# A change to a kernel

A Trainium2 kernel in raw Bass. Each change is traced through the code before it is run; then its result is given, and at the end why.

## The inputs

From the reference program:

~~~python
D_MODEL = 1024
BATCH = 1
SEQ = 256
DEPTH = 2
D_FF = 2816
N_NORMS = 6
EPS = 1e-6
HEAD_DIM = 64
CONV_CH = 512
CONV_K = 31
SWA_HQ = 8
SWA_HKV = 2
SWA_G = SWA_HQ // SWA_HKV
WINDOW = 128
BLK = 128
FOX_H = 16
AB_IN = 2 * CONV_CH + SWA_HQ * HEAD_DIM + 2 * SWA_HKV * HEAD_DIM
AB_OUT = CONV_CH + SWA_HQ * HEAD_DIM
FOX_IN = 3 * FOX_H * HEAD_DIM + FOX_H
FOX_OUT = FOX_H * HEAD_DIM
NEG = -1e30
CHUNK = 64
N_A_LAYERS = DEPTH // 2
N_B_LAYERS = DEPTH - N_A_LAYERS
A_HEADS = 8
A_DQK = D_MODEL // 16
A_DV = D_MODEL // 8
A_QK = A_HEADS * A_DQK
A_V = A_HEADS * A_DV
A_IN = 2 * A_QK + 2 * A_V + 2 * A_HEADS
B_HEADS = 16
B_DH = D_MODEL // B_HEADS
B_DIM = B_HEADS * B_DH
LEFT_CHUNKS = 8
BAND = (LEFT_CHUNKS + 1) * CHUNK
MAX_REL = 256
N_REL = 2 * MAX_REL + 1
D_FF_2 = -(-8 * D_MODEL // (3 * 256)) * 256
NEG_INIT = -1e30
_drawn_inputs = setup_inputs
def setup_inputs(seed=0):
    out = dict(first_inputs(seed))
    for name, value in second_inputs(seed + 1).items():
        if name != "x":
            out[name + "_2"] = value
    return out
def setup_inputs(seed=0):
    import zlib
    import numpy as np
    out = dict(_drawn_inputs(seed))
    spreads = {}
    factors = {'a_g_head_2': 4.106, 'b_rel_bias_2': 8.0, 'kv_norm_g_2': 5.711}
    for name, (base, spread) in spreads.items():
        noise = np.random.default_rng([zlib.crc32(name.encode()), seed]).standard_normal(out[name].shape)
        drawn = base * np.exp(spread * noise) if base else spread * noise
        out[name] = __import__('jax').numpy.asarray(drawn.astype(out[name].dtype))
    for name, factor in factors.items():
        out[name] = (out[name] * factor).astype(out[name].dtype)
    return out
~~~

## The kernel

This version passes the check below. Parts that the changes do not touch are left out, as marked.

~~~python
import itertools
from contextlib import ExitStack
import concourse.bass as bass
from concourse import mybir
F32 = mybir.dt.float32
F32R = mybir.dt.float32r
BF16 = mybir.dt.bfloat16
ALU = mybir.AluOpType
ACT = mybir.ActivationFunctionType
AX_X = mybir.AxisListType.X
P = 128
S = 256
T = S // P
D = 1024
KB = D // P
FF = 2816
FC = 256
NC = FF // FC
PIECE = 2048
RING = 3
CH = 512
CB = CH // P
TAPS = 31
# ... lines 24 to 47 left out
N_ONES = 5
PHASES = 4
TURNS = 8
PE_CB = 3
def plan():
    steps, piece = [], 0
    def add(kind, n_pieces=0, **more):
        nonlocal piece
        steps.append(dict(kind=kind, piece=piece, n=n_pieces, **more))
# ... lines 57 to 126 left out
    for r, s in enumerate([x for x in steps if x.get("defer")]):
        at = steps.index(s) + 1
# ... lines 129 to 146 left out
def program(nc, A, out):
    steps, n_pieces = plan()
# ... lines 149 to 152 left out
    with ExitStack() as ctx:
        def sb(name, shape, dt=F32):
            return ctx.enter_context(nc.sbuf_tensor(name, shape, dt))
        def sem(name):
            return ctx.enter_context(nc.semaphore(name))
        raw = [sb(f"raw{i}", [P, PIECE]) for i in range(RING)]
        w_hi = [sb(f"w_hi{i}", [P, PIECE], F32R) for i in range(RING)]
        w_lo = [sb(f"w_lo{i}", [P, PIECE], F32R) for i in range(RING)]
# ... lines 161 to 183 left out
        ones = sb("ones", [P, P])
# ... lines 185 to 199 left out
        vt = sb("vt", [P, T, D])
# ... lines 201 to 211 left out
        conv_stand = [v.rearrange("p (g n) -> p g n", n=32) for v in (vt[:, 0, :], vt[:, 1, :], junk[:, :])]
# ... lines 213 to 244 left out
        rmass = sb("rmass", [P, 48, T])
        hs_ms = sb("hs_ms", [P, T, 8])
# ... lines 247 to 252 stand in the diff
        def half_cols(v, t, half):
            return v[:, t, half * 512:(half + 1) * 512]
        raw_landed = [sem(f"raw_landed{i}") for i in range(RING)]
# ... lines 256 to 262 stand in the diff
        zw_landed = sem("zw_landed")
        og_landed = sem("og_landed")
        consts_made = sem("consts_made")
# ... lines 266 to 273 left out
        xt_hi_made = sem("xt_hi_made")
        xt_lo_made = sem("xt_lo_made")
        gu_tile0 = sem("gu_tile0")
# ... lines 277 to 337 left out
        def ffn_weights(s):
            i = s["index"]
            if s["block"] == 1:
                return [A[n][i // 2, i % 2] for n in ("ffn_w_gate", "ffn_w_up", "ffn_w_down")]
            return [A[n][i - 4] for n in ("ffn_w_gate_2", "ffn_w_up_2", "ffn_w_down_2")]
        IN_W = {SWA: A["ab_w_in"][0], FOX: A["fox_w_in"][0], MLSTM: A["a_w_in_2"][0]}
        OUT_W = {SWA: A["ab_w_out"][0], FOX: A["fox_w_out"][0], MLSTM: A["a_w_out_2"][0],
                 REL: A["b_w_o_2"][0]}
        IN_COL = {(SWA, "a"): 0, (SWA, "q"): 2 * CH, (SWA, "kv"): 3 * CH,
                  (FOX, "q"): 0, (FOX, "k"): D, (FOX, "v"): 2 * D, (FOX, "z"): 3 * D,
                  (MLSTM, "q"): 0, (MLSTM, "k"): 512, (MLSTM, "v"): 1024, (MLSTM, "o"): 2048,
                  (MLSTM, "z"): 3072, (REL, "k"): 0, (REL, "v"): D, (REL, "q"): 0}
        def proj_source(s):
# ... lines 351 to 353 left out
            part, at = what[0], int(what[1])
            w = (A["w_kv_2"] if part in "kv" else A["b_w_q_2"][0]) if m == REL else IN_W[m]
            return w, IN_COL[m, part] + (256 if part == "a" else 512) * at
        def next_splits(make):
# ... lines 358 to 360 left out
                    make(state[0])
                    state[0] += 1
            def skip_to(p):
# ... lines 364 to 370 stand in the diff
            return (n // 2) ^ (s["mixer"] == SWA)
        def evacuated(n):
            chunks = [x["scaled"] for x in steps if x["kind"] == "proj"][:n]
# ... lines 374 to 386 left out
        n_z_ln = []
        def group_place(s, g):
            if s["kind"] == "mix":
# ... lines 390 to 395 stand in the diff
        def _(sp):
            def piece(p, pairs, more=0):
                slot = p % RING
                if p >= RING or not isinstance(more, int):
                    sp.wait_ge(lo_made, p - RING + 1 + more)
                for dst, src in pairs(raw[slot]):
                    sp.dma_start(dst, src).then_inc(raw_landed[slot], 16)
            def gate_up(wg, wu, c, half):
                def pairs(r):
                    v = r[:, :].rearrange("p (k n) -> p k n", k=4)
                    return [(v[:, :, 0:FC], rows(wg, half * 512, 4, c * FC, FC)),
                            (v[:, :, FC:2 * FC], rows(wu, half * 512, 4, c * FC, FC))]
                return pairs
            def down(wd, c):
                def pairs(r):
                    v = r[:, :].rearrange("p (k n) -> p k n", k=2)
                    return [(v[:, k, :], wd[bass.ds(c * FC + k * P, P), :]) for k in range(2)]
# ... lines 413 to 429 left out
                    return [(v[:, 4 * k:4 * k + 4, :], rows(w, 512 * k, 4, c0, 256)) for k in range(2)]
                return pairs
            for s in steps:
# ... lines 433 to 441 stand in the diff
                        piece(q + 1, gate_up(wg, wu, c, 1), more)
                        piece(q + 2, down(wd, c - 1), more)
                    chunk(1, p + 2)
                    with sp.Fori(2, NC) as c:
                        chunk(c, p + 5, 3 * (c - 2))
                    piece(p + 3 * NC - 1, down(wd, NC - 1))
                elif s["kind"] == "proj" and s["n"]:
# ... lines 449 to 451 left out
                    elif s["what"][0] == "a":
                        for half in range(2):
                            piece(p + half, gate_up(w[:, 0:CH], w[:, CH:2 * CH], int(s["what"][1]), half))
# ... lines 455 to 463 left out
                elif s["kind"] == "final":
                    for t in range(T):
                        sp.wait_ge(xn_made, 4 * n_pre + 2 * t + 2)
                        sp.dma_start(out[0, t * P:(t + 1) * P, :], xn[:, t, :]).then_inc(stored, 16)
            sp.wait_ge(stored, 16 * T)
        @block.gpsimd
        def _(pool):
            def spread(v, n=P):
                return v.partition_broadcast(n)
            def gate_columns(m):
                pool.dma_start(zw[:, :, 0:16], rows(IN_W[m], 0, KB, IN_COL[m, "z"], 16)).then_inc(zw_landed, 16)
                bias = A["fox_b_f"][0] if m == FOX else A["a_b_gate_2"][0]
                pool.dma_start(z_bias[:, :], spread(bias)).then_inc(zw_landed, 16)
            n_const = 0
            def const(ins):
                nonlocal n_const
                n_const += 1
                ins.then_inc(consts_made, 1)
            def select(m, pattern, base, mult, fill, op=ALU.not_equal):
                pool.wait_ge(consts_made, n_const)
# ... lines 484 to 486 left out
            select(ident[:, :], [[-1, P]], 0, 1, 1.0)
            const(nc.gpsimd.memset(epst[:, :], EPS))
# ... lines 489 to 495 stand in the diff
                    else:
                        pool.wait_ge(xn_made, 4 * (last["at"] + 1))
                name, *at = s["g"]
                v = A[name]
                for i in at:
                    v = v[i]
                pool.dma_start(gain[u % 2][:, :], spread(v)).then_inc(gain_landed[u % 2], 16)
            def weigh(m):
                piece = [s["piece"] for s in steps if s["kind"] == "mix" and s["mixer"] == m][0] + 1
                raw_piece, hi_piece, lo_piece = (v[piece % RING] for v in (raw, w_hi, w_lo))
                for u in range(PAIRS[m]):
                    h, pr = 2 * (PAIR0[m] + u), prob[u % 3]
                    pool.wait_ge(rmass_made, RMASS0[m] + u + 1)
                    for q in range(T):
                        cols = slice(P * q, P * q + P * (q + 1))
# ... lines 511 to 514 left out
                    if 2 <= u < 6:
                        part = slice(512 * (u - 2), 512 * (u - 1))
                        pool.wait_ge(hi_made, piece + 1)
                        pool.wait_ge(lo_made, piece)
                        ins = nc.gpsimd.tensor_tensor(lo_piece[:, part], raw_piece[:, part],
# ... lines 520 to 526 stand in the diff
            select(upper[:, :], [[1, P]], 0, -1, 0.0, ALU.is_ge)
            const(nc.gpsimd.memset(ident_b[:, :], 0.0))
            select(ident_b[:, :], [[-1, P]], 0, 1, 1.0)
            const(nc.gpsimd.memset(causal_b[:, :], 0.0))
            select(causal_b[:, :].rearrange("p (g n) -> p g n", g=3)[:, 0:3:2, :], [[0, 2], [-1, P]], 0, 1, NEG, ALU.is_ge)
            for cols, base in ((slice(0, P), 0), (slice(P, 3 * P), P)):
                const(nc.gpsimd.iota(dist[:, cols], pattern=[[-1, cols.stop - cols.start]], base=base,
                                     channel_multiplier=1, allow_small_or_imprecise_dtypes=True))
            for h in range(8):
                pool.wait_ge(consts_made, n_const)
# ... lines 537 to 547 left out
            gain_load(1)
            pool.dma_start(conv_rows[0:TAPS, :], A["conv_w"][0]).then_inc(small_landed, 16)
            for n, name in enumerate(("conv_b", "conv_ln_g", "conv_ln_b")):
                pool.dma_start(conv_rows[TAPS + n:TAPS + n + 1, :], A[name]).then_inc(small_landed, 16)
            pool.dma_start(sinks[:, :], spread(A["swa_sinks"][0])).then_inc(small_landed, 16)
            pool.wait_ge(consts_made, N_CONST)
            late = A["conv_w"][0][:, (CB - PE_CB) * P:CH]
# ... lines 555 to 560 left out
            for u, s in enumerate(gained):
                if u + 2 < len(gained):
                    ahead = gained[u + 2]
                    if ahead.get("loads") == MLSTM:
# ... lines 565 to 567 left out
                        pool.wait_ge(x_added, 4 * ahead["post"]["at"])
                        pool.dma_start(og_gain, spread(A["a_g_head_2"][0])).then_inc(og_landed, 16)
                    if ahead.get("loads") == REL:
                        pool.wait_ge(hs_made, T * HEADS[MLSTM])
                        table = A["b_rel_bias_2"]
# ... lines 573 to 576 left out
                    gain_load(u + 2)
# ... lines 578 to 581 left out
                    if s["kind"] == "pre" and s["to_swa"]:
                        for pad in (slice(0, TAPS - 1), slice(S + TAPS - PHASES, S + TAPS - 1)):
# ... lines 584 to 586 left out
                        for c in range(4):
                            for n in range(PHASES):
                                at = TAPS - 1 - n
                                pool.dma_start(a_phases[32 * n:32 * n + 32, :, c, at:at + S],
                                               a_late[32 * c:32 * c + 32, :, :]).then_inc(conv_spread, 16)
        @block.scalar
        def _(act):
# ... lines 594 to 601 left out
            def hi(p, more=0, more_landed=0):
                slot = p % RING
                act.wait_ge(raw_landed[slot], landed(p) + more_landed)
                if p >= RING or not isinstance(more, int):
# ... lines 606 to 611 stand in the diff
                linked()
                nc.scalar.activation(dst, ln, ACT.Exp, scale=-0.5).then_inc(made, 1)
            def post_square(s, t):
# ... lines 615 to 618 left out
                else:
                    act.wait_ge(piece_used, s["piece"])
# ... lines 621 to 623 left out
                link(nc.scalar.activation(junk[:, :].rearrange("p (b n) -> p b n", b=2), y_bank(t),
                                          ACT.Square, scale=D ** -0.5 / s["scale"],
                                          accum_out=pssq[:, t:t + 1]))
                eps = epst if s["scale"] == 1.0 else eps4t
                root(pssq[:, t:t + 1], plnv[:, t:t + 1], prstd[:, t:t + 1], eps[:, 0:1], prstd_made)
            def pre_square(s, t):
# ... lines 630 to 636 stand in the diff
                root(ssq[:, t:t + 1], lnv[:, t:t + 1], rstd[:, t:t + 1], epst[:, 0:1], rstd_made)
            def turn(s, *groups):
                for g in groups:
                    t, half, bank = group_place(s, g)
                    if s["kind"] == "again":
                        act.wait_ge(piece_used, s["piece"] - 1 + half)
                    act.wait_ge(turned, 4 * s["turn"] + g + 1)
                    nc.scalar.copy(xt_hi[:, 4 * half:4 * half + 4, t * P:(t + 1) * P],
                                   ps[:, bank, :].rearrange("p (k n) -> p k n", k=4)).then_inc(xt_hi_made, 1)
            def norms(s):
                p, post = s["piece"], s["post"]
                if s["kind"] == "final":
                    for t in range(T):
                        post_square(post, t)
                    for t in range(T):
                        pre_square(s, t)
                else:
                    if post:
                        post_square(post, 0)
                        hi_upto(p + 1)
                        turn(s, 0)
# ... lines 658 to 668 stand in the diff
                        nc.scalar.preload_act_table_set(SILU_TABLES)
            def ffn(s):
                f, p = s["index"], s["piece"]
                def hidden_hi(src, dst):
                    nc.scalar.copy(dst[:, :, :], src).then_inc(ht_hi_made, 1)
                def chunk_(c, odd, more=0, more_landed=0, pieces=True, copy=False):
                    if copy:
                        act.wait_ge(piece_used, p + 4 + more)
                        nc.scalar.copy(gu_part, ps[:, GU_LOOP:GU_LOOP + 4, S:2 * S]).then_inc(gu_copied, 1)
# ... lines 678 to 686 left out
                for t, used in enumerate(((gu_tile0, f + 1), (piece_used, p + 2))):
                    act.wait_ge(*used)
                    act.wait_ge(rstd_made, T * s["stat"] + t + 1)
                    nc.scalar.activation(sg[:, t, :], ps[:, GU_BANKS[0][t], 0:FC], ACT.Silu,
# ... lines 691 to 694 left out
                nc.scalar.copy(r_row[:, :], ps[:, R_BANK, 0:S]).then_inc(r_row_made, 1)
# ... lines 696 to 699 left out
                with act.Fori(2, NC - 1, 2) as c:
                    chunk_(c, 0, 3 * (c - 1), 32 * (c - 1), copy=True)
                    chunk_(c + 1, 1, 3 * c, 32 * c, copy=True)
# ... lines 703 to 705 left out
                hi_skip(end)
                hi_upto(end)
            def proj(s):
# ... lines 709 to 730 left out
                if s.get("spread"):
                    act.wait_ge(r_row_turned, s["r"] + 1)
                    nc.scalar.copy(r_row[:, :], ps[:, b0 + 2, 0:S]).then_inc(r_row_made, 1)
# ... lines 734 to 737 left out
                if s["n"]:
                    act.wait_ge(piece_used, last + 1)
                if s.get("first") and s.get("defer"):
                    act.wait_ge(rstd_made, T * (s["stat"] + 1))
                if form == "token":
                    at = 512 * int(what[1])
# ... lines 744 to 749 left out
                elif form == "gates":
                    act.wait_ge(gates_made, GATES[m] + 1)
                    linked()
                    nc.scalar.copy(z_rows, ps[:, Z_BANK, 0:S]).then_inc(z_rows_made, 1)
# ... lines 754 to 771 left out
            def proj_swa(s):
                what, b0, last = s["what"], half_of(s), s["piece"] + s["n"] - 1
                if s["form"] == "glu":
# ... lines 775 to 782 left out
                    else:
                        act.wait_ge(r_row_turned, s["r"] + 1)
                        nc.scalar.copy(r_row[:, :], ps[:, b0 + 2, 0:S]).then_inc(r_row_made, 1)
                        act.wait_ge(a_turned, 1)
                        nc.scalar.copy(a_late[:, 0, :], ps[:, 3, 0:S]).then_inc(a_late_made, 1)
                        hi_upto(last + RING - 1)
                    act.wait_ge(piece_used, last + 1)
# ... lines 790 to 798 left out
                elif what == "q0":
# ... lines 800 to 803 left out
                    act.wait_ge(piece_used, last + 1)
# ... lines 805 to 811 left out
                else:
                    act.wait_ge(piece_used, last + 1)
# ... lines 814 to 837 left out
            def turned_probs(m, u):
                act.wait_ge(prob_turned, PAIR0[m] + u + 1)
                nc.scalar.copy(prob_t[u % 2][:, :, :], ps[:, 4:6, 0:3 * P]).then_inc(prob_t_made, 1)
            def values_hi(m, u):
                act.wait_ge(o_made, PAIR0[m] + u + 1)
                nc.scalar.copy(xt_hi[:, O_BLOCK[m] + u, :], ps[:, o_bank(m, u), 0:S]).then_inc(o_hi_made, 1)
# ... lines 844 to 868 left out
            def mix_swa(s):
# ... lines 870 to 892 left out
                for g, two in enumerate(twos):
# ... lines 894 to 899 left out
                    nc.scalar.copy(xt_hi[:, two, :], a_sq[:, two, :]).then_inc(conv_hi, 1)
                nc.scalar.preload_act_table_set(TABLES)
                hi_upto(p + RING)
            def pair_squares(u):
# ... lines 904 to 909 left out
                for e in range(2):
                    for t in range(T):
                        part, j = 2 * (2 * (u % 2) + e) + t, 2 * u + e
                        ins = nc.scalar.activation(junk[:, part * P:(part + 1) * P],
# ... lines 914 to 917 left out
                if u % 2:
                    act.wait_ge(hs_sq, u + 1)
                    four = slice(2 * u - 2, 2 * u + 2)
                    link(nc.scalar.activation(hs_ms[:, :, four], hs_ms[:, :, four], ACT.Ln, bias=epst[:, 0:1],
                                              scale=1.0 / P))
                    linked()
                    nc.scalar.activation(hs_r[:, :, four], hs_ms[:, :, four], ACT.Exp, scale=-0.5)\
# ... lines 925 to 934 stand in the diff
                    norms(s)
                elif k == "again":
                    hi_upto(s["piece"] + RING - 1)
# ... lines 938 to 951 left out
        def _(dve):
# ... lines 953 to 960 left out
            def lo(p, more=0):
                slot = p % RING
                dve.wait_ge(hi_made, p + 1 + more)
# ... lines 964 to 972 stand in the diff
                if s["g"] is None:
                    if t == 0:
                        dve.wait_ge(y_tile0, s["y"] + 1)
                    else:
                        dve.wait_ge(piece_used, s["piece"])
# ... lines 978 to 980 left out
                g = use_gain(s)
                nc.vector.scalar_tensor_tensor(out=half_cols(xn, t, half), in0=y, scalar=prstd[:, t:t + 1],
                                               in1=g[:, half * 512:(half + 1) * 512],
                                               op0=ALU.mult, op1=ALU.mult).then_inc(normed_y, 1)
# ... lines 985 to 996 stand in the diff
                    dve.wait_ge(rstd_made, T * (s["stat"] + 1) - (T - 1 - t if s["kind"] != "again" else 0))
                    ins = nc.vector.scalar_tensor_tensor(
                        out=half_cols(xn, t, half), in0=half_cols(x, t, half), scalar=rstd[:, t:t + 1],
# ... lines 1000 to 1007 left out
            def turn(s, *groups):
                for g in groups:
                    t, half, bank = group_place(s, g)
                    dve.wait_ge(xt_hi_made, 4 * s["turn"] + g + 1)
                    place = (slice(None), slice(4 * half, 4 * half + 4), slice(t * P, (t + 1) * P))
                    nc.vector.tensor_tensor(xt_lo[place], ps[:, bank, :].rearrange("p (k n) -> p k n", k=4),
                                            xt_hi[place].bitcast(F32), ALU.subtract).then_inc(xt_lo_made, 1)
            def norms(s):
                p, post = s["piece"], s["post"]
                if s["kind"] == "final":
                    for t in range(T):
                        post_tile(post, t)
# ... lines 1020 to 1022 left out
                def both(t, half):
                    if post:
                        post_half(post, t, half)
# ... lines 1026 to 1033 stand in the diff
                turn(s, 2, 3)
                lo_upto(p + RING - 1)
                if s.get("again"):
                    dve.wait_ge(turned, 4 * (s["turn"] + 1))
# ... lines 1038 to 1044 left out
            def ffn(s):
                f, p = s["index"], s["piece"]
                def hidden_lo(src, odd):
                    nc.vector.tensor_tensor(ht_lo[odd][:, :, :], src, ht_hi[odd][:, :, :].bitcast(F32),
                                            ALU.subtract).then_inc(ht_lo_made, 1)
                r_wide = r_by(2)
                def chunk_(c, odd, more=0, pieces=True, banks=None):
                    wide = lambda bank: ps[:, bank, :].rearrange("p (k n) -> p k n", k=2)
                    used = p + 4 + more if pieces else p + 3 * NC - 2
                    dve.wait_ge(piece_used, used)
                    if banks:
                        nc.vector.tensor_tensor(sg[:, :, :], wide(banks[0]), r_wide, ALU.mult)\
                            .then_inc(gate_scaled, 1)
                        dve.wait_ge(ht_lo_made, NC * f + c)
                        nc.vector.tensor_tensor(hid[:, :, :], wide(banks[1]), r_wide, ALU.mult)\
                            .then_inc(up_scaled, 1)
                    else:
                        summed = 2 * (NC - 3) * f + 2 * (c - 2)
                        dve.wait_ge(gu_copied, (NC - 3) * f + c - 1)
                        for n, dst in enumerate((sg, hid)):
                            if n == 1:
                                dve.wait_ge(ht_lo_made, NC * f + c)
                            two = slice(GU_LOOP + 2 * n, GU_LOOP + 2 * n + 2)
# ... lines 1068 to 1120 left out
            def proj_swa(s):
                what, b0, last = s["what"], half_of(s), s["piece"] + s["n"] - 1
                if s["form"] == "glu":
# ... lines 1124 to 1139 left out
                    if g == 0:
                        dve.wait_ge(consts_made, N_CONST)
# ... lines 1142 to 1157 left out
                else:
                    dve.wait_ge(piece_used, last + 1)
                    nc.vector.tensor_tensor(kt[:, 0, :], ps[:, b0, 0:S], r_row[:, :], ALU.mult)\
                        .then_inc(proj_scaled, 1)
            def proj(s):
# ... lines 1163 to 1186 left out
                if s["scaled"]:
                    lo_upto(last + (1 if what == EARLY.get(m) or decays else RING - 1))
                    blocks, at = ps[:, half_of(s):half_of(s) + 4, 0:S], 4 * int(what[1])
                    dve.wait_ge(piece_used, last + 1)
# ... lines 1191 to 1199 left out
                if form == "gates":
# ... lines 1201 to 1230 left out
                    for sign in range(2):
                        for part in range(1, 3):
                            at = 24 * sign + 8 * part
# ... lines 1234 to 1259 left out
                if what in ("o0", "o1"):
                    dve.wait_ge(*evacuated(s["chunk"] + 1))
                    at = 512 * int(what[1])
                    part = o_gate[:, :, at:at + 512]
# ... lines 1264 to 1303 left out
            def values_lo(m, u):
                dve.wait_ge(o_hi_made, O_PAIR0[m] + u + 1)
                kb = O_BLOCK[m] + u
                nc.vector.tensor_tensor(xt_lo[:, kb, :], ps[:, o_bank(m, u), 0:S], xt_hi[:, kb, :].bitcast(F32),
                                        ALU.subtract).then_inc(o_lo_made, 1)
# ... lines 1309 to 1318 left out
            def mix(s):
# ... lines 1320 to 1344 left out
                else:
                    values_lo(m, U - 2)
                    values_lo(m, U - 1)
                    dve.wait_ge(lo_made, p + 2)
# ... lines 1349 to 1373 left out
            def conv_block(b):
                dve.wait_ge(conv_summed, b + 1)
                at = CB - PE_CB + b
# ... lines 1377 to 1434 left out
            def conv_end():
                for g, two in enumerate(twos):
                    dve.wait_ge(conv_hi, g + 1)
                    nc.vector.tensor_tensor(xt_lo[:, two, :], a_sq[:, two, :], xt_hi[:, two, :].bitcast(F32),
                                            ALU.subtract).then_inc(conv_lo, 1)
            def row_masks():
                dve.wait_ge(consts_made, 2)
# ... lines 1442 to 1454 left out
            for s in steps:
                k = s["kind"]
                if k in ("pre", "final"):
                    if k == "pre" and s["stat"] == 1:
                        dve.wait_ge(consts_made, N_CONST)
# ... lines 1460 to 1479 left out
        def _(pe):
# ... lines 1481 to 1494 left out
            def split(p, more=0):
                pe.wait_ge(lo_made, p + 1 + more)
            def x_blocks(kb, t):
                place = (slice(None), kb, slice(t * P, (t + 1) * P))
                return xt_hi[place], xt_lo[place]
            def turn(s, *groups):
                for g in groups:
                    t, half, bank = group_place(s, g)
                    if s["kind"] == "mix":
                        pe.wait_ge(hs_gated, g + 1)
                    else:
                        pe.wait_ge(xn_made, 4 * s["at"] + g + 1)
                    for k in range(4):
                        c0 = (4 * half + k) * P
                        ins = nc.tensor.transpose(ps[:, bank, k * P:(k + 1) * P], xn[:, t, c0:c0 + P],
                                                  ident[:, :])
                    ins.then_inc(turned, 1)
# ... lines 1512 to 1537 left out
            def first_product(s, banks, tile0):
                p, pre = s["piece"], steps[steps.index(s) - 1]
                turn_at = 4 * s["after_turn"]
                def blocks(t, half, part, low=False, start=False, stop=False):
                    w = (w_lo if low else w_hi)[(p + half) % RING]
                    for k in range(4):
                        ins = nc.tensor.matmul(ps[:, banks[t], :], x_blocks(4 * half + k, t)[part],
                                               w[:, 512 * k:512 * (k + 1)], start=start and k == 0,
                                               stop=stop and k == 3)
                    return ins
                for t in range(T):
                    pe.wait_ge(xt_hi_made, turn_at + 2 * t + 1)
                    pe.wait_ge(hi_made, p + 1)
                    blocks(t, 0, 0, start=True)
                    turn(pre, 2 * t + 1)
                    split(p)
                    blocks(t, 0, 0, low=True)
                    pe.wait_ge(xt_lo_made, turn_at + 2 * t + 1)
                    ins = blocks(t, 0, 1)
                    if t == 1:
                        ins.then_inc(piece_used, 1)
                    pe.wait_ge(xt_hi_made, turn_at + 2 * t + 2)
                    pe.wait_ge(hi_made, p + 2)
                    blocks(t, 1, 0)
                    if t == 0:
                        if pre["to_swa"]:
                            conv_weights(1)
                        turn(pre, 2)
                    pe.wait_ge(xt_lo_made, turn_at + 2 * t + 2)
                    blocks(t, 1, 1)
                split(p + 1)
                for t in range(T):
                    ins = blocks(t, 1, 0, low=True, stop=True)
# ... lines 1571 to 1576 stand in the diff
                    ins = nc.tensor.matmul(ps[:, bank, t * P:(t + 1) * P], ones[:, :], r_diag[:, t, :],
                                           start=True, stop=True)
                ins.then_inc(r_row_turned, 1)
            def ffn(s):
                f, p = s["index"], s["piece"]
                def gate_up(q, more=0, banks=None, between=lambda: None):
                    for half in range(2):
                        slot = (q + half) % RING
                        if banks:
                            split(q + half, more)
                        else:
                            pe.wait_ge(hi_made, q + half + 1 + more)
                        for k in range(4):
                            kb = 4 * half + k
                            col = [slice(512 * k + b * P, 512 * k + (b + 1) * P) for b in range(4)]
                            if banks:
                                ins = threes([(ps[:, banks[b // 2], (b % 2) * S:(b % 2 + 1) * S],
                                               xt_hi[:, kb, :], xt_lo[:, kb, :], w_hi[slot][:, col[b]],
                                               w_lo[slot][:, col[b]], (kb, b % 2) == (0, 0),
                                               (kb, b % 2) == (KB - 1, 1)) for b in (0, 2, 1, 3)], stands="w")
                                continue
                            for b in range(4):
                                nc.tensor.matmul(ps[:, GU_LOOP + b, :], w_hi[slot][:, col[b]], xt[:, kb, :],
                                                 start=kb == 0, stop=False)
                        if not banks:
                            split(q + half, more)
                            for k, b in itertools.product(range(4), range(4)):
                                kb = 4 * half + k
                                col = slice(512 * k + b * P, 512 * k + (b + 1) * P)
                                ins = nc.tensor.matmul(ps[:, GU_LOOP + b, 0:S], w_lo[slot][:, col], xt_hi[:, kb, :],
                                                       start=False, stop=kb == KB - 1)
                        ins.then_inc(piece_used, 1)
                        if half == 0:
                            between()
                def down_block(q, k, t, odd, start=False, stop=False):
                    h = (slice(None), k, slice(t * P, (t + 1) * P))
                    col = [slice(k * D + n * 512, k * D + (n + 1) * 512) for n in range(2)]
                    return threes([(ps[:, 2 * t + n, :], ht_hi[odd][h], ht_lo[odd][h], w_hi[q % RING][:, col[n]],
                                    w_lo[q % RING][:, col[n]], start and k == 0, stop and k == 1)
                                   for n in range(2)])
                def down(chunk, q, odd, more=0, start=False):
                    pe.wait_ge(ht_lo_made, f * NC + chunk + 1)
                    split(q, more)
# ... lines 1620 to 1622 left out
                    ins.then_inc(piece_used, 1)
                def step(c, q, odd, more=0):
                    pe.wait_ge(up_scaled, (NC - 1) * f + c - 1)
                    gate_up(q, more)
                    down(c - 1, q + 2, 1 - odd, more)
                def rows_between():
                    pe.wait_ge(hid_made, (NC + 1) * f + T)
                    for k in range(2):
                        for t in range(T):
                            ins = nc.tensor.transpose(ps[:, HT_BANK, k * S + t * P:k * S + (t + 1) * P],
                                                      hid[:, t, k * P:(k + 1) * P], ident[:, :])
# ... lines 1634 to 1641 stand in the diff
                with pe.Fori(2, NC - 1, 2) as c:
                    step(c, p + 5, 0, 3 * (c - 2))
                    step(c + 1, p + 5, 1, 3 * (c - 1))
                q = p + 3 * NC - 2
                pe.wait_ge(up_scaled, (NC - 1) * f + NC - 2)
                gate_up(q - 2, banks=GU_LAST)
                pe.wait_ge(ht_lo_made, f * NC + NC - 1)
                split(q)
# ... lines 1650 to 1653 left out
                split(q + 1)
                down_block(q + 1, 0, 0, 0)
                down_block(q + 1, 1, 0, 0, stop=True).then_inc(y_tile0, 1)
                down_block(q, 1, 1, 1).then_inc(piece_used, 1)
                down_block(q + 1, 0, 1, 0)
                down_block(q + 1, 1, 1, 0, stop=True).then_inc(piece_used, 1)
# ... lines 1660 to 1666 left out
            def proj(s):
# ... lines 1668 to 1670 left out
                if what in ("v0", "a0"):
                    first_product(s, (b0, b0 + 1), False)
                    return
                n = steps.index(s)
                after, twice = steps[n + 1], steps[n - 1]["kind"] == "again"
                pe.wait_ge(xt_lo_made, 4 * (s["after_turn"] + 1) - 2 * twice)
# ... lines 1677 to 1683 left out
                if form == "gates":
                    pe.wait_ge(consts_made, N_CONST)
# ... lines 1686 to 1702 left out
                elif form == "both":
# ... lines 1704 to 1713 left out
                    ins.then_inc(piece_used, 1)
                else:
                    if m == MLSTM and what in ("q0", "v1"):
                        pe.wait_ge(prob_made, PAIR0[m] + (1 if what == "q0" else 2))
                    for half in range(2):
# ... lines 1719 to 1721 left out
                        if twice and half == 1:
                            pe.wait_ge(xt_lo_made, 4 * (s["after_turn"] + 1))
                        for two, k in ((two, k) for two in ((0, 2) if by_two else (0,)) for k in range(4)):
                            if two and k == 0:
                                pe.wait_ge(xt_lo_made, 4 * (s["after_turn"] + 1))
# ... lines 1727 to 1739 left out
                        ins.then_inc(piece_used, 1)
# ... lines 1741 to 1760 left out
            def conv_block(b):
# ... lines 1762 to 1766 left out
                for q in range(TURNS):
                    for c in range(4):
                        at = PHASES * q
# ... lines 1770 to 1773 left out
            def mix_swa(s):
# ... lines 1775 to 1803 left out
                ins.then_inc(piece_used, 1)
# ... lines 1805 to 1884 left out
            def mix(s):
# ... lines 1886 to 1902 left out
                if m == MLSTM:
# ... lines 1904 to 1906 left out
                    pe.wait_ge(xt_lo_made, 4 * s["turn"] + 2)
# ... lines 1908 to 1918 left out
            def out_piece(s, n, tiles=range(T)):
                q, half = s["piece"] + n, out_half(s, n)
                split(q)
                for t in tiles:
                    ins = half_product(ps[:, 2 * t + n, :], q, half, t, (4 * half, None))
                if t == T - 1:
                    ins.then_inc(piece_used, 1)
            def out_(s):
                m = s["mixer"]
                if m == MLSTM:
                    pe.wait_ge(xt_lo_made, 4 * (s["after_turn"] + 1))
# ... lines 1930 to 1934 left out
                pre = steps[steps.index(s) + 2]
                for t, n in ((0, 0), (0, 1), (1, 0), (1, 1)):
                    if t == 0:
                        split(q + n)
                    o, ends, early = ps[:, 2 * t + n, :], (None, 4 * half + 3), ()
                    if (t, n) == (1, 1) and pre.get("early"):
                        early = (0, 1)
                        half_product(o, q + n, half, t, ends, early)
                        turn(pre, 0)
                    ins = half_product(o, q + n, half, t, ends, range(len(early), 4))
                    if t == 1:
                        ins.then_inc(piece_used, 1)
                    elif n == 1:
                        ins.then_inc(y_tile0, 1)
            pe.wait_ge(consts_made, 2)
# ... lines 1950 to 1955 stand in the diff
                        conv_weights(0)
                elif k == "ffn":
                    ffn(s)
                elif k == "proj":
                    proj(s)
                elif k == "mix":
                    pe.wait_ge(consts_made, N_CONST)
# ... lines 1963 to 1968 left out
_INS = ["x", "norm_g", "ffn_w_gate", "ffn_w_up", "ffn_w_down", "ab_w_in", "conv_w", "conv_b",
# ... lines 1970 to 1973 left out
def kernel(**inputs):
# ... lines 1975 to 1984 left out
    out = nc.dram_tensor("out_0_dram", (1, S, D), F32, kind="ExternalOutput").ap()
# ... lines 1986 to 1988 left out
~~~

## The check

Each version is built for the chip and then run in the instruction-level simulator with its race detector on. The run must end, and the outputs must be finite and agree with the reference within bounds. A version can fail by a data race, a semaphore race, a deadlock, NaN or inf, wrong values, a read of memory that it has not written, or a refusal by the build. The simulator fills memory that was never written with NaN and refuses most reads of bytes that still belong to an earlier tile.

## Change 1, to the kernel above

~~~diff
--- before.py
+++ after.py
@@ -247,6 +247,8 @@
         hs_r = sb("hs_r", [P, T, 8])
         ps = ctx.enter_context(nc.psum_tensor("ps", [P, 8, 512], F32))
         y_bank = lambda t: ps[:, 2 * t:2 * t + 2, :]
+        g_row = vt[0:1, 0, :]
+        G_BANK = 0
         GU_BANKS = {0: (4, 6), 1: (5, 7)}
         GU_LAST, GU_LOOP = (4, 5), 4
         HT_BANK, R_BANK = 3, 2
@@ -256,7 +258,11 @@
         hi_made = sem("hi_made")
         lo_made = sem("lo_made")
         piece_used = sem("piece_used")
-        x_landed = [sem(f"x_landed{t}") for t in range(T)]
+        x_landed = [sem(f"x_landed{n}") for n in range(3)]
+        first_landed = [sem(f"first_landed{k}") for k in range(4)]
+        g_row_landed = sem("g_row_landed")
+        g_spread = sem("g_spread")
+        first_hi_made = sem("first_hi_made")
         small_landed = sem("small_landed")
         gain_landed = [sem(f"gain_landed{i}") for i in range(2)]
         rel_landed = sem("rel_landed")
@@ -364,7 +370,10 @@
                 state[0] = p
             return upto, skip_to
         def landed(p):
-            return 32 * (p // RING + 1)
+            return 32 * (p // RING + (p % RING > 0))
+        def first_part(n, k):
+            w = ffn_weights(steps[1])[n]
+            return raw[0][:, 512 * k + FC * n:512 * k + FC * (n + 1)], w[k * P:(k + 1) * P, 0:FC]
         def chunks_before(s):
             return sum(1 for x in steps[:steps.index(s)] if x["kind"] == "proj")
         def out_half(s, n):
@@ -390,6 +399,8 @@
                 return g % 2, g // 2, g + 2 * (g >= 2)
             if s["kind"] == "again":
                 return g % 2, g // 2, g
+            if not s["at"]:
+                return g // 2, g % 2, (5, 2, 7, 3)[g]
             return g // 2, g % 2, (5, 6, 5, 6)[g] if s["to_swa"] else (5, 6, 7, 5)[g]
         block = ctx.enter_context(nc.Block())
         @block.sync
@@ -433,9 +444,13 @@
                 p = s["piece"]
                 if s["kind"] == "ffn":
                     wg, wu, wd = ffn_weights(s)
-                    piece(p, gate_up(wg, wu, 0, 0))
                     if s["index"] == 0:
-                        sp.dma_start(x[:, 1, :], A["x"][0, P:S, :]).then_inc(x_landed[1], 16)
+                        sp.dma_start(half_cols(x, 0, 0), A["x"][0, 0:P, 0:512]).then_inc(x_landed[0], 16)
+                        for k in range(4):
+                            sp.dma_start(*first_part(0, k)).then_inc(first_landed[k], 16)
+                        sp.dma_start(x[:, 1, :], A["x"][0, P:S, :]).then_inc(x_landed[2], 16)
+                    else:
+                        piece(p, gate_up(wg, wu, 0, 0))
                     piece(p + 1, gate_up(wg, wu, 0, 1))
                     def chunk(c, q, more=0):
                         piece(q, gate_up(wg, wu, c, 0), more)
@@ -489,7 +504,7 @@
             const(nc.gpsimd.memset(eps4t[:, :], 4 * EPS))
             def gain_load(u):
                 s = gained[u]
-                if u >= 2:
+                if u > 2:
                     last = gained[u - 2]
                     if last["kind"] == "post":
                         pool.wait_ge(normed_y, 4 * (last["at_normed"] + 1))
@@ -520,7 +535,6 @@
                                                       hi_piece[:, part].bitcast(F32), ALU.subtract)
                         if u == 5:
                             ins.then_inc(lo_made, 1)
-            gain_load(0)
             const(nc.gpsimd.memset(ones[:, :], 1.0))
             const(nc.gpsimd.memset(mean_w[:, :], 1.0 / CH))
             const(nc.gpsimd.memset(upper[:, :], 1.0))
@@ -606,6 +620,10 @@
                     act.wait_ge(piece_used, p - RING + 1 + more)
                 nc.scalar.copy(w_hi[slot][:, :], raw[slot][:, :]).then_inc(hi_made, 1)
             hi_upto, hi_skip = next_splits(hi)
+            def first_hi(k):
+                part = slice(512 * k, 512 * (k + 1))
+                act.wait_ge(first_landed[k], 32)
+                nc.scalar.copy(w_hi[0][:, part], raw[0][:, part]).then_inc(first_hi_made if k < 3 else hi_made, 1)
             def root(src, ln, dst, eps_tile, made):
                 linked()
                 link(nc.scalar.activation(ln, src, ACT.Ln, bias=eps_tile))
@@ -630,7 +648,8 @@
                 if s["post"]:
                     act.wait_ge(x_added, 4 * s["post"]["at"] + 2 * t + 2)
                 else:
-                    act.wait_ge(x_landed[t], 16)
+                    for n in ((0, 1), (2,))[t]:
+                        act.wait_ge(x_landed[n], 16)
                 linked()
                 link(nc.scalar.activation(junk[:, :], x[:, t, :], ACT.Square, scale=D ** -0.5,
                                           accum_out=ssq[:, t:t + 1]))
@@ -658,11 +677,16 @@
                         post_square(post, 1)
                         turn(s, 1)
                     else:
+                        first_hi(0)
                         turn(s, 0)
+                        for k in range(1, 4):
+                            first_hi(k)
+                        hi_skip(1)
+                        turn(s, 1, 2, 3)
                         hi_upto(p + 1)
-                        turn(s, 1)
                     pre_square(s, 0)
-                    turn(s, 2, 3)
+                    if post:
+                        turn(s, 2, 3)
                     hi_upto(p + RING - 1)
                     pre_square(s, 1)
                     if s["to_ffn"]:
@@ -925,10 +949,12 @@
                         .then_inc(hs_rstd, 1)
             def out_(s):
                 hi_upto(s["piece"] + 4)
-            act.dma_start(x[:, 0, :], A["x"][0, 0:P, :]).then_inc(x_landed[0], 16)
+            act.dma_start(g_row, A["norm_g"][0, 0:1, :]).then_inc(g_row_landed, 16)
+            act.dma_start(half_cols(x, 0, 1), A["x"][0, 0:P, 512:D]).then_inc(x_landed[1], 16)
+            for k in range(4):
+                act.dma_start(*first_part(1, k)).then_inc(first_landed[k], 16)
             nc.scalar.preload_act_table_set(TABLES)
             act.wait_ge(consts_made, 4)
-            hi_upto(0)
             for s in steps:
                 k = s["kind"]
                 if k in ("pre", "final"):
@@ -964,9 +990,17 @@
                 nc.vector.tensor_tensor(w_lo[slot][:, :], raw[slot][:, :], w_hi[slot][:, :].bitcast(F32),
                                         ALU.subtract).then_inc(lo_made, 1)
             lo_upto, lo_skip = next_splits(lo)
+            def first_lo():
+                for k in range(4):
+                    part = slice(512 * k, 512 * (k + 1))
+                    dve.wait_ge(*((first_hi_made, k + 1) if k < 3 else (hi_made, 1)))
+                    ins = nc.vector.tensor_tensor(w_lo[0][:, part], raw[0][:, part], w_hi[0][:, part].bitcast(F32),
+                                                  ALU.subtract)
+                ins.then_inc(lo_made, 1)
+                lo_skip(1)
             def use_gain(s):
                 u = s["use"]
-                dve.wait_ge(gain_landed[u % 2], 16 * (u // 2 + 1))
+                dve.wait_ge(gain_landed[u % 2], 16 * (u // 2 + u % 2))
                 return gain[u % 2]
             def post_half(s, t, half):
                 y, xh = ps[:, 2 * t + half, :], half_cols(x, t, half)
@@ -985,12 +1019,16 @@
                 dve.wait_ge(normed_y, 4 * s["at_normed"] + 2 * t + half + 1)
                 nc.vector.tensor_tensor(xh, xh, half_cols(xn, t, half), ALU.add).then_inc(x_added, 1)
             def pre_half(s, t, half):
-                g = use_gain(s)[:, half * 512:(half + 1) * 512]
+                if s["at"]:
+                    g = use_gain(s)[:, half * 512:(half + 1) * 512]
+                else:
+                    dve.wait_ge(g_spread, half + 1)
+                    g = ps[:, G_BANK + half, :]
                 if s["kind"] != "again":
                     if s["post"]:
                         dve.wait_ge(x_added, 4 * s["post"]["at"] + 2 * t + half + 1)
                     else:
-                        dve.wait_ge(x_landed[t], 16)
+                        dve.wait_ge(x_landed[2 if t else half], 16)
                 if s.get("defer"):
                     ins = nc.vector.tensor_tensor(half_cols(xn, t, half), half_cols(x, t, half), g, ALU.mult)
                 else:
@@ -1026,8 +1064,12 @@
                     pre_half(s, t, half)
                 both(0, 0)
                 both(0, 1)
-                lo_upto(p)
-                turn(s, 0)
+                if post:
+                    lo_upto(p)
+                    turn(s, 0)
+                else:
+                    turn(s, 0)
+                    first_lo()
                 both(1, 0)
                 turn(s, 1)
                 both(1, 1)
@@ -1571,6 +1613,47 @@
                     if t == 0 and tile0:
                         ins.then_inc(gu_tile0, 1)
                 ins.then_inc(piece_used, 1)
+            def spread_first_gain():
+                pe.wait_ge(consts_made, N_ONES)
+                pe.wait_ge(g_row_landed, 16)
+                for half in range(2):
+                    nc.tensor.matmul(ps[:, G_BANK + half, :], ones[0:1, :], g_row[:, half * 512:(half + 1) * 512],
+                                     start=True, stop=True).then_inc(g_spread, 1)
+            def opening_product(s, banks):
+                pre = steps[steps.index(s) - 1]
+                def blocks(t, half, part, low=False, start=False, stop=False):
+                    w = (w_lo if low else w_hi)[half]
+                    for k in range(4):
+                        if start:
+                            pe.wait_ge(*((first_hi_made, k + 1) if k < 3 else (hi_made, 1)))
+                        ins = nc.tensor.matmul(ps[:, banks[t], :], x_blocks(4 * half + k, t)[part],
+                                               w[:, 512 * k:512 * (k + 1)], start=start and k == 0,
+                                               stop=stop and k == 3)
+                    return ins
+                pe.wait_ge(xt_hi_made, 1)
+                blocks(0, 0, 0, start=True)
+                turn(pre, 1)
+                pe.wait_ge(xt_lo_made, 1)
+                blocks(0, 0, 1)
+                split(0)
+                blocks(0, 0, 0, low=True)
+                turn(pre, 2)
+                pe.wait_ge(xt_hi_made, 3)
+                blocks(1, 0, 0, start=True)
+                turn(pre, 3)
+                blocks(1, 0, 0, low=True)
+                pe.wait_ge(xt_lo_made, 3)
+                blocks(1, 0, 1).then_inc(piece_used, 1)
+                pe.wait_ge(hi_made, 2)
+                pe.wait_ge(xt_hi_made, 4)
+                for t in range(T):
+                    blocks(t, 1, 0)
+                pe.wait_ge(xt_lo_made, 4)
+                for t in range(T):
+                    blocks(t, 1, 1)
+                split(1)
+                blocks(0, 1, 0, low=True, stop=True).then_inc(gu_tile0, 1)
+                blocks(1, 1, 0, low=True, stop=True).then_inc(piece_used, 1)
             def rows_of_root(s, bank):
                 pe.wait_ge(r_diag_made, s["r"] + 1)
                 for t in range(T):
@@ -1634,8 +1717,9 @@
                     ins.then_inc(ht_turned, 1)
                     rows_of_root(s, R_BANK)
                 if f == 0:
-                    pe.wait_ge(consts_made, N_ONES)
-                first_product(s, GU_BANKS[0], True)
+                    opening_product(s, GU_BANKS[0])
+                else:
+                    first_product(s, GU_BANKS[0], True)
                 gate_up(p + 2, banks=GU_BANKS[1], between=rows_between)
                 pe.wait_ge(r_row_made, s["r"] + 1)
                 down(0, p + 4, 0, start=True)
@@ -1950,6 +2034,8 @@
             for s in steps:
                 k = s["kind"]
                 if k == "pre":
+                    if not s["at"]:
+                        spread_first_gain()
                     if not s["early"]:
                         turn(s, 0)
                     if s["to_swa"]:
~~~

### Trace

1. Hunks in order.
- Adds `g_row = vt[0:1, 0, :]` and `G_BANK = 0`.
- `x_landed` becomes 3 semaphores. New: `first_landed[4]`, `g_row_landed`, `g_spread`, `first_hi_made`.
- `landed(p)` changes, and `first_part` is new.
- `group_place` gives banks (5, 2, 7, 3) to the step with `at` 0.
- SP loads half of x tile 0, four gate parts, then x tile 1. Piece 0 no longer goes through `piece`.
- Pool drops `gain_load(0)`, and the wait in `gain_load` applies only from u = 3.
- ACT gains `first_hi`, new waits in `pre_square`, a new order in `norms`, and opening DMAs.
- DVE gains `first_lo`, new `use_gain` counts, and `pre_half` reading PSUM.
- PE gains `spread_first_gain` and `opening_product`, called for f == 0.

2. Landing counts. Piece 0 now adds nothing to `raw_landed[0]`. `32 * (p // RING + (p % RING > 0))` gives p=1: 32, p=2: 32, p=3: 32, p=4: 64, p=6: 64. Slot 0 receives its first 32 from piece 3 and its second from piece 6, so these match. Slots 1 and 2 keep their old values. The loops add `more_landed` in steps of 32 to such a base, so a middle trip shifts equally.

3. Parts of piece 0. `first_part(0, k)` fills columns 512k..512k+255 and `first_part(1, k)` fills 512k+256..512k+511, from weight rows 128k.. and columns 0:256. The view in `gate_up` has gate at `0:FC` and up at `FC:2*FC` of each 512, the same layout. Each `first_landed[k]` gets 16 from SP and 16 from ACT, and `act.wait_ge(first_landed[k], 32)` is the full sum, so it cannot pass on a partial transfer. Together k = 0..3 cover all 2048 columns.

4. Does anything else split piece 0 twice or skip one? `hi_skip(1)` sets the state to 1, and `hi_upto(p + 1)` then makes piece 1. `lo_skip(1)` does the same before `lo_upto(p + RING - 1)`. `hi_made` reaches 1 from k = 3 alone and `lo_made` reaches 1 from the last subtraction. SP's piece 3 waits `lo_made` >= 1, reached after the last reader of `raw[0]`; ACT's reads precede it through `first_hi_made`/`hi_made`.

5. x. Half 0 of tile 0 is `x_landed[0]`, half 1 is `x_landed[1]`, tile 1 is `x_landed[2]`. `x_landed[2 if t else half]` picks the right one, and `pre_square` waits for 0 and 1, then 2. Each has one increment of 16.

6. Gain row. `g_row` is DMAed into partition 0 of vt, and PE waits `g_row_landed` 16. `ones` is const number 5: ident memset, its select, epst, eps4t, ones. `N_ONES = 5` matches. Operands are [1,128] and [1,512] F32, both starting at partition 0, and the output is one full bank of 512 fp32. Every partition gets 1·g. DVE waits `g_spread` half+1 before reading bank 0 or 1. Its other tensor is x in SBUF, so there is only one PSUM input, as the Trainium skill's PSUM page requires.

7. Could another writer of vt hit `g_row` before PE reads it? The visible use is `conv_stand`, whose third member is `junk`, which early squares overwrite; that suggests the stand is filled later. A DVE writer after `pre_half` is ordered through `g_spread`. Pool's loads in lines 555-560 and the body of `row_masks` are left out, so their targets cannot be checked.

8. Gain ring. Slot 0 first receives load 2, slot 1 receives load 1. `16 * (u // 2 + u % 2)` gives u=1: 16, u=2: 16, u=3: 32, u=4: 32, matching the loads. Load 2 has no wait, but the first norm no longer reads `gain[0]`, so no reader precedes it. Load 3 still waits on `normed_y`. The lost `xn_made` wait might have covered lines 578-581 at u = 0; these are left out.

9. Order across engines at the opening.
- PE: spread, turn 0 (`xn_made` 1).
- ACT: `first_hi(0)`, turn 0 (`turned` 1), `first_hi(1..3)`, giving `xt_hi_made` 1 and `hi_made` 1.
- PE: first block of tile 0, then turn 1 (`xn_made` 2, already made by `both(0, 1)`).
- DVE: turn 0 gives `xt_lo_made` 1, and `first_lo` gives `lo_made` 1, needing only ACT work already done.
- PE: passes `xt_lo_made` 1 and `split(0)`. Turn 2 needs `xn_made` 3, from `both(1, 0)`, directly after `first_lo`.
- ACT: turn 1 then turn 2, giving `xt_hi_made` 3. DVE turn 1 needs 2, then makes `xn_made` 4.
- PE: turn 3, with `xt_hi_made` 3 and `xn_made` 4. ACT turn 3 gives 4, then hi(1). DVE turns 2 and 3 give `xt_lo_made` 4.
- PE: `hi_made` 2, `xt_hi_made` 4 and `xt_lo_made` 4 all arrive. `split(1)` needs lo(1), which follows hi(1).

No cycle appears. `defer` must hold for this norm, or DVE would wait for `rstd_made` before ACT's turn 0; the removed order also had turn 0 before `pre_square`, so it holds.

10. Does each matmul have its data? blocks(1,0,1) reads the low part of tile 1 half 0, group 2, after `xt_lo_made` 3. blocks(0,1,0) reads group 1 high after 4. Each tile gets hi·hi, lo·hi and hi·lo for both halves: six calls per tile, 24 matmuls. `start` is true only at the first k; `stop` only in the last call. Banks 4 and 6 are separate, and no other group opens in them meanwhile.

11. Bank reuse. Transposes use 5, 2, 7, 3. `gate_up` on banks 5 and 7 comes after `xt_lo_made` 4, so all readers are done. `rows_between` on banks 3 and 2 is later still. Down products start in banks 0 and 1 long after `xn_made` 4, by which point DVE has read the gain. The writes to banks 0 and 1 and the first transpose touch different banks, so no collision.

12. Release counts. The first `piece_used` increment follows blocks(1, 0, 1), the last reader of slot 0 in PE order, and matmuls complete in order. `gu_tile0` becomes 1 and `piece_used` 2 at the end, the values ffn expects with f = 0, p = 0. ACT's hi(3) needs `piece_used` 1.

13. Other `first_product` callers are untouched. `not s["at"]` is reached only for a norm step, since mix and again return earlier; the cumulative `xn_made` index makes 0 unique.

14. Forecast. No printed line shows a fault. The riskiest new access is the gain row in vt beside the unseen early Pool and DVE work; its PE read is closed by `g_row_landed` and its PSUM use by `g_spread`. The bank reuse is closed by `pe.wait_ge(xt_lo_made, 4)`. A pass is expected.

Verdict before the run: it passes the check (chance of passing: 87 in 100).

### Result

The version passed the check. It also gave the right result on a Trainium2 chip.

## Why change 1 passed

A near version failed with a data race:

~~~text
PsumBankConflict: PSUM bank conflict (core 0): PE WRITE(ps) and the earlier DVE READ(ps) both use PSUM bank 6, partitions 0-31, and nothing orders them: the earlier instruction is DVE instruction #16 and engine PE is only synchronized with DVE instructions through #15.
Prior Instruction I-2493 : DVE TensorTensor wait:S[xt_hi_made]>=2 out=[dt.float32r@xt_set+2304:[[4096, 128], [512, 4], [1, 128]]] in=[dt.float32@ps_set+3072:[[4096, 128], [1, 512]], dt.float32@xt_set+2048:[[4096, 128], [512, 4], [1, 128]]] op=AluOpType.subtract  update:S[xt_lo_made]++1
[cut]
~~~

From that version to this one:

~~~diff
--- before.py
+++ after.py
@@ -400,4 +400,6 @@
             if s["kind"] == "again":
                 return g % 2, g // 2, g
+            if not s["at"]:
+                return g // 2, g % 2, (5, 2, 7, 3)[g]
             return g // 2, g % 2, (5, 6, 5, 6)[g] if s["to_swa"] else (5, 6, 7, 5)[g]
         block = ctx.enter_context(nc.Block())
~~~

The place that could most easily break is PSUM bank 6. `opening_product` runs with `GU_BANKS[0]`, banks 4 and 6, and starts tile 1 with `blocks(1, 0, 0, start=True)`. Before that PE has waited for `xt_lo_made` 1, `xt_hi_made` 3 and, in `turn(pre, 2)`, `xn_made` 3. None covers DVE's low-part subtraction for group 1, which makes `xt_lo_made` 2.

The line `return g // 2, g % 2, (5, 2, 7, 3)[g]` puts that group in bank 2, so its read cannot meet the product in bank 6.

The near version lacked the line and fell back to `(5, 6, 7, 5)`, putting group 1 in bank 6. The message names that DVE subtraction: `wait:S[xt_hi_made]>=2`, input at ps_set+3072, which is 6 × 512. PE was ordered only through DVE #15, fitting the `xn_made` 3 increment of `both(1, 0)` just before it. The PE instruction is cut from the message; likely it is the first matmul of `blocks(1, 0, 0, start=True)`.

The earlier kernel used bank 6 for both, but `first_product` waited `xt_lo_made` for `turn_at + 2 * t + 2` in tile 0 before opening tile 1. The message and the Trainium skill's PSUM page give the rule: two engines on one bank and quadrant must be ordered.

The trace in hindsight. The forecast was right. Steps 10 and 11 decided it: "Banks 4 and 6 are separate" and "Transposes use 5, 2, 7, 3" together keep the products off the transposed groups. They never name the missing `xt_lo_made` 2 before tile 1 opens, and step 14 ranks the gain row as the riskiest access and credits `pe.wait_ge(xt_lo_made, 4)` with the bank reuse. That wait covers the later `gate_up` on banks 5 and 7; the opening of bank 6 rests on the new bank tuple. Step 6 counts the `ones` constant partly over left-out lines; steps 7 and 8 leave open the early users of vt and the lost Pool wait, and step 9 infers `defer`. The passing run found no fault there in the simulator.

To carry over. When a product is reordered to start before the low-part reads of transposed groups are waited for, list the bank of each pending group and compare it with the bank that the product opens.
